# A change to a kernel

A Trainium2 kernel in raw Bass. Each change is traced through the code before it is run; then its result is given, and at the end why.

## The inputs

From the reference program:

~~~python
D_MODEL = 1024
BATCH = 1
SEQ = 512
DEPTH = 2
N_CONV_LAYERS = DEPTH // 2
N_ATTN_LAYERS = DEPTH - N_CONV_LAYERS
CONV_WIDTH = 31
WINDOW_DILATIONS = ((128, 1), (512, 4), (2048, 16))
N_GROUPS = len(WINDOW_DILATIONS)
HEADS_PER_GROUP = 8
HEAD_DIM = 128
GROUP_WIDTH = HEADS_PER_GROUP * HEAD_DIM
Q_WIDTH = N_GROUPS * GROUP_WIDTH
ATTN_OUT_WIDTH = HEADS_PER_GROUP * HEAD_DIM
ATTN_BLOCK = 128
ROPE_THETA = 500000.0
ROT_DIM = HEAD_DIM // 4
NEG_INF = -1e30
N_EXPERTS = 64
TOP_K = 8
EXPERT_DIM = 256
SHARED_DIM = 256
ROUTED_SCALE = 2.5
MOE_ROWS = 128
DEEPNORM_ALPHA = (2.0 * DEPTH) ** 0.25
DEEPNORM_BETA = (8.0 * DEPTH) ** -0.25
LN_EPS = 1e-5
kernel_name = "yoco_conformer_dilated_attn_moe"
_drawn_inputs = setup_inputs
def setup_inputs(seed: int = 0) -> dict:
    key = jax.random.key(seed)
    ks = iter(jax.random.split(key, 32))
    f32 = jnp.float32
    def nrm(shape, scale):
        return jax.random.normal(next(ks), shape, f32) * scale
    D = D_MODEL
    nA, nB = N_CONV_LAYERS, N_ATTN_LAYERS
    return {
        "x": nrm((BATCH, SEQ, D), 1.0),
        "positions": jnp.broadcast_to(jnp.arange(SEQ, dtype=jnp.int32), (BATCH, SEQ)),
        "ln1_g": 1.0 + nrm((DEPTH, D), 0.02),
        "ln1_b": nrm((DEPTH, D), 0.02),
        "ln2_g": 1.0 + nrm((DEPTH, D), 0.02),
        "ln2_b": nrm((DEPTH, D), 0.02),
        "conv_w_in": nrm((nA, D, 2 * D), D ** -0.5),
        "conv_b_in": nrm((nA, 2 * D), 0.02),
        "conv_w_dw": nrm((nA, CONV_WIDTH, D), CONV_WIDTH ** -0.5),
        "conv_b_dw": nrm((nA, D), 0.02),
        "conv_ln_g": 1.0 + nrm((nA, D), 0.02),
        "conv_ln_b": nrm((nA, D), 0.02),
        "conv_w_out": nrm((nA, D, D), D ** -0.5 * DEEPNORM_BETA),
        "conv_b_out": nrm((nA, D), 0.02),
        "w_kv": nrm((D, 2 * Q_WIDTH), D ** -0.5),
        "attn_w_q": nrm((nB, D, Q_WIDTH), D ** -0.5),
        "attn_w_o": nrm((nB, ATTN_OUT_WIDTH, D), ATTN_OUT_WIDTH ** -0.5 * DEEPNORM_BETA),
        "router_w": nrm((DEPTH, D, N_EXPERTS), D ** -0.5),
        "router_bias": nrm((DEPTH, N_EXPERTS), 0.01),
        "exp_w_gate": nrm((DEPTH, N_EXPERTS, D, EXPERT_DIM), D ** -0.5),
        "exp_w_up": nrm((DEPTH, N_EXPERTS, D, EXPERT_DIM), D ** -0.5),
        "exp_w_down": nrm((DEPTH, N_EXPERTS, EXPERT_DIM, D), EXPERT_DIM ** -0.5 * DEEPNORM_BETA),
        "sh_w_gate": nrm((DEPTH, D, SHARED_DIM), D ** -0.5),
        "sh_w_up": nrm((DEPTH, D, SHARED_DIM), D ** -0.5),
        "sh_w_down": nrm((DEPTH, SHARED_DIM, D), SHARED_DIM ** -0.5 * DEEPNORM_BETA),
    }
def setup_inputs(seed=0):
    import zlib
    import numpy as np
    out = dict(_drawn_inputs(seed))
    spreads = {}
    factors = {'conv_ln_b': 2.699, 'conv_b_in': 2.946, 'conv_ln_g': 2.91}
    for name, (base, spread) in spreads.items():
        noise = np.random.default_rng([zlib.crc32(name.encode()), seed]).standard_normal(out[name].shape)
        drawn = base * np.exp(spread * noise) if base else spread * noise
        out[name] = __import__('jax').numpy.asarray(drawn.astype(out[name].dtype))
    for name, factor in factors.items():
        out[name] = (out[name] * factor).astype(out[name].dtype)
    return out
~~~

## The kernel

This version passes the check below. Parts that the changes do not touch are left out, as marked.

~~~python
from contextlib import ExitStack
import numpy as np
import concourse.bass as bass
from concourse import mybir
F32 = mybir.dt.float32
I32 = mybir.dt.int32
U32 = mybir.dt.uint32
F32R = mybir.dt.float32r
ALU = mybir.AluOpType
ACT = mybir.ActivationFunctionType
AXX = mybir.AxisListType.X
P = 128
D = 1024
KT = D // P
T = 512
NT = T // P
# ... lines 17 to 19 left out
QW = 3 * D
# ... lines 21 to 24 left out
NB = E + OVER
CH = 2048
SLOTS = 6
PIECES = 3
ALPHA = float(4.0 ** 0.25)
EPS = 1e-5
NEG = -1e30
QSCALE = float(128 ** -0.5)
ROUTED_SCALE = 2.5
MAGIC = 12582912.0
TWO_PI = (6.28125, 0.0019350051879882812, 3.0198280420415554e-07)
PI_LO = 3.1415925
def build(nc, x, positions, ln1_g, ln1_b, ln2_g, ln2_b, conv_w_in, conv_b_in, conv_w_dw, conv_b_dw,
# ... lines 38 to 44 stand in the diff
    with ctx:
        def sb(name, shape, dt=F32):
            return ctx.enter_context(nc.sbuf_tensor(name, shape, dt))
        def sem(name):
            return ctx.enter_context(nc.semaphore(name))
        ident = sb("ident", [P, P])
        before = sb("before", [P, P])
        ones = sb("ones", [P, P])
        inv_d = sb("inv_d", [P, P])
# ... lines 54 to 57 left out
        imod = sb("imod", [P, P], I32)
        RW = sb("RW", [P, 2, KT, E])
        RB = sb("RB", [P, 2, E])
        LNG = sb("LNG", [P, D])
        LNB = sb("LNB", [P, D])
        cosT = sb("cosT", [32, T])
        sinT = sb("sinT", [32, T])
# ... lines 65 to 67 left out
        IDX = sb("IDX", [P, NB], U32)
        GTAB = sb("GTAB", [P, NB])
        IDXG = sb("IDXG", [P, 2], U32)
        IDXS = sb("IDXS", [P, 2], U32)
        base1 = sb("base1", [P, E])
        over_c = sb("over_c", [P, E])
        erow = sb("erow", [1, NB], I32)
# ... lines 75 to 83 left out
        extra = sb("extra", [1, 1], I32)
        etmp = sb("etmp", [32, 2], I32)
# ... lines 86 to 88 left out
        s8i = sb("s8i", [P, NT * 8], I32)
        b8i = sb("b8i", [P, NT * 8], I32)
        p8i = sb("p8i", [P, NT * 8], I32)
# ... lines 92 to 108 left out
        X, XT, BIG, W = lay_out([("X", [NT, D], F32),
                                 ("XT", [KT, T], F32),
                                 ("BIG", [23552], F32),
                                 ("W", [SLOTS, CH], F32)])
        WL0, WL1, WH, XL, _, XH = lay_out([("WL0", [2, CH], F32R), ("WL1", [2, CH], F32R), ("WH", [2, 2, CH], F32R),
                                           ("XL", [2, D], F32R), ("to_XH", [15616 - 10240], F32), ("XH", [2, D], F32R)])
        WL = (WL0, WL1)
        _, XTH, _, RAW, PH, PL, XTL = lay_out([("to_XTH", [NT, D], F32), ("XTH", [KT, T], F32R), ("to_RAW", [23552], F32),
                                               ("RAW", [PIECES, D], F32), ("PH", [PIECES, D], F32R),
                                               ("PL", [PIECES, D], F32R), ("XTL", [KT, T], F32R)])
        sb("all_layouts", [P, 2 * NT * D + 23552 + 3 * PIECES * D + KT * T])
        def big(at, *shape):
            n = int(np.prod(shape))
            ap = BIG[:, at:at + n]
            if len(shape) == 2:
                return ap.rearrange("p (a b) -> p a b", a=shape[0])
            if len(shape) == 3:
                return ap.rearrange("p (a b c) -> p a b c", a=shape[0], b=shape[1])
            return ap
        HALO = TAPS - 1
        HP = big(0, KT, HALO + T)
        Y = big(4352, KT, T)
        SG = big(8448, 2, T)
        SQ = big(9472, 2, T)
        RS = big(10496, T)
        DWR = BIG[0:TAPS, 11008:11008 + D]
        ROT = BIG[0:32, 16384:16384 + 4 * T].rearrange("p (a b) -> p a b", a=4)
        POSI = BIG[0:32, 18432:18432 + T]
        BOUT = big(15360, D)
        TP = big(18944, 4, T)
        Y2 = big(20992, 4, T)
        V = BIG[:, 0:12288].rearrange("p (g n c) -> p g n c", g=3, n=NT)
        O0 = big(12288, NT, D)
        O12 = big(0, NT, D)
        QT = big(16384, 2, 2, T)
        KTT = big(18432, 2, 2, T)
        PR = big(20480, NT, 256)
        PRT = big(21504, 8, P)
        RT = BIG[0:32, 22528:22528 + 2 * T].rearrange("p (a b) -> p a b", a=2)
        OT = big(4096, HEADS, T)
        SC, BI, BR, MK, GS, GT, SLM = (big(256 * i, NT, E) for i in range(7))
        EQ = BIG[:, 2048:4096].rearrange("p (n j e) -> p n j e", n=NT, j=8)
        EG = BIG[:, 4096:6144].rearrange("p (n j e) -> p n j e", n=NT, j=8)
        SLs = big(7424, 2, F)
        UPs = big(7936, 2, F)
        HSs = big(8448, 2, F)
        HTs = big(8960, 2, F)
# ... lines 156 to 161 stand in the diff
        SLm = big(19712, 2, F)
        Hm = big(20224, 2, F)
        HTm = big(20736, 2, F)
        s_vec, s_posd, s_zero = sem("vec_loaded"), sem("pos_loaded"), sem("zeros_stored")
        s_xin = [sem(f"x_loaded{n}") for n in range(NT)]
        s_rw = sem("router_loaded")
        s_gb = sem("ln_vectors_loaded")
        s_w = [sem(f"chunk{i}_loaded") for i in range(SLOTS)]
        s_cst = sem("constants_ready")
# ... lines 171 to 178 left out
        s_mu, s_yc, s_sq, s_vm = sem("mean_ready"), sem("centred"), sem("squared"), sem("variance_steps")
        s_std, s_t, s_z = sem("conv_std"), sem("conv_normed"), sem("conv_silu")
        s_mix = [sem(f"mix{i}_product") for i in range(2)]
        s_res = sem("residual_added")
        s_nvar, s_nstd, s_norm = sem("norm_variance"), sem("norm_std"), sem("norm_out")
        s_xr = [sem(f"xrows_stored{i}") for i in range(2)]
        s_rt = sem("router_logits")
        s_sc = sem("router_scores")
        s_mk = sem("router_mask")
# ... lines 188 to 195 stand in the diff
        s_ssl = [sem(f"shared_silu{i}") for i in range(2)]
        s_sh = [sem(f"shared_hidden{i}") for i in range(2)]
        s_sht = [sem(f"shared_hidden_T{i}") for i in range(2)]
        s_she = [sem(f"shared_hidden_T_copied{i}") for i in range(2)]
        s_sy = [sem(f"shared_product{i}") for i in range(2)]
        s_sye = [sem(f"shared_out{i}") for i in range(2)]
        s_ax = [sem("acc_low_tile"), sem("acc_high_tile")]
        s_acc = [[sem(f"acc_stored{i}_{k}") for k in range(2)] for i in range(2)]
        s_xg0 = [sem(f"gather_cleared{i}") for i in range(2)]
        s_mw = [[sem(f"expert_w{i}_{k}") for k in range(SLOTS)] for i in range(2)]
        s_ga = [[sem(f"gathered{i}_{k}") for k in range(2)] for i in range(2)]
        s_tx = [sem(f"gather_transposed{i}") for i in range(2)]
        s_xh = [sem(f"rows_high{i}") for i in range(2)]
        s_xl = [sem(f"rows_low{i}") for i in range(2)]
        s_wh = [sem(f"weights_high{i}") for i in range(2)]
        s_wl = [sem(f"weights_low{i}") for i in range(2)]
        s_gu = [sem(f"gate_up{i}") for i in range(2)]
        s_sl = [sem(f"expert_silu{i}") for i in range(2)]
        s_hd = [sem(f"expert_hidden{i}") for i in range(2)]
        s_ht = [sem(f"hidden_transposed{i}") for i in range(2)]
        s_he = [sem(f"hidden_T_copied{i}") for i in range(2)]
# ... lines 217 to 223 stand in the diff
        s_s, s_m, s_p = sem("scores_ready"), sem("row_max_ready"), sem("probs_ready")
        s_pt, s_pte = sem("probs_transposed"), sem("probs_T_copied")
        s_o, s_oe = sem("pv_product"), sem("pv_copied")
        s_st0, s_st1 = sem("stats_out"), sem("stats_in")
        s_ic = [sem(f"indices_copied{i}") for i in range(2)]
        s_go = sem("indirect_dmas_released")
        s_veh = sem("v_copied_odd")
        s_dve_w = sem("mix_exponents")
        s_wexp, s_wts = sem("mix_exp"), sem("mix_weighted")
# ... lines 233 to 255 left out
        for i, (key, src, k, freed) in enumerate(order):
            if i == n_first:
                freed_first = list(owner)
                for g in range(3):
                    for hf in range(2):
                        at = QW + g * D + hf * 512
                        pieces += [w_kv[2 * P * q:2 * P * (q + 1), at:at + 512].rearrange("(k p) n -> p k n", p=P)
                                   for q in range(4)]
                for h, g in [(h, 0) for h in range(HEADS)] + [(h, g) for h in range(HEADS) for g in (1, 2)]:
                    at = g * D + h * P
# ... lines 266 to 292 left out
        def _(sp):
# ... lines 294 to 298 left out
            def ln_vectors(r):
# ... lines 300 to 302 left out
                sp.dma_start(LNG[:, :], g[r // 2:r // 2 + 1, :].broadcast_to([P, D])).then_inc(s_gb, 16)
                sp.dma_start(LNB[:, :], b[r // 2:r // 2 + 1, :].broadcast_to([P, D])).then_inc(s_gb, 16)
            def store_xrows(l):
                for n in range(NT):
                    sp.wait_ge(s_norm, 2 * NT * l + n + 1)
                    sp.dma_start(xrows[n * P:(n + 1) * P, :], X[:, n, :]).then_inc(s_xr[l], 16)
            def moe(l):
                freed = freed_first if l == 0 else freed_last
                def load(slot, e):
                    s, c = slot // 3, slot % 3
                    if c < 2:
                        src = (exp_w_gate, exp_w_up)[c][l, bass.ds(e, 1)].rearrange("e (p k) n -> p (e k) n", p=P)
                        dst = W[:, slot, :].rearrange("p (k n) -> p k n", k=KT)
                    else:
                        src = exp_w_down[l, bass.ds(e, 1)].rearrange("e (k p) n -> p (e k) n", p=P)
                        dst = W[:, slot, :].rearrange("p (k n) -> p k n", k=2)
                    sp.dma_start(dst, src).then_inc(s_mw[l][slot], 16)
                def store_acc(n):
                    sp.wait_ge(s_ax[n // 2], 2 * l + n % 2 + 1)
                    sp.dma_start(acc[n * P:(n + 1) * P, :], AXB[:, n % 2, :]).then_inc(s_acc[l][n % 2], 16)
# ... lines 323 to 337 left out
                n = sp.value_load(extra[0:1, 0:1], min_val=0, max_val=OVER // 2) + E // 2
                def load_gate_up(b, s):
                    e = sp.value_load(erow[0:1, bass.ds(b, 1)], min_val=0, max_val=E - 1)
# ... lines 341 to 343 left out
                def load_down(b, s):
                    e = sp.value_load(erow[0:1, bass.ds(b, 1)], min_val=0, max_val=E - 1)
                    sp.wait_ge(s_yd[l], b - 1)
                    load(3 * s + 2, e)
                load_gate_up(2, 0)
                with sp.Fori(0, n - 2) as it:
                    load_gate_up(it * 2 + 3, 1)
                    load_down(it * 2 + 2, 0)
                    load_gate_up(it * 2 + 4, 0)
                    load_down(it * 2 + 3, 1)
# ... lines 354 to 363 stand in the diff
                sp.dma_start(vec_rows[at:at + k, :], v.rearrange("a (k p) -> (a k) p", p=P)).then_inc(s_vec, 16)
            sp.dma_start(DWR, conv_w_dw[0]).then_inc(s_vec, 16)
            for n in range(NT):
                sp.dma_start(X[:, n, :], x[0, n * P:(n + 1) * P, :]).then_inc(s_xin[n], 16)
            load_chunk(0)
            load_chunk(1)
            sp.dma_start(POSI.bitcast(I32), positions.broadcast_to([32, T])).then_inc(s_posd, 16)
            sp.dma_start(invf[:, :], inv_freq).then_inc(s_posd, 16)
            for i in range(2, 6):
                load_chunk(i)
            sp.dma_start(BOUT, conv_b_out.broadcast_to([P, D])).then_inc(s_gb, 16)
            ln_vectors(0)
            for l in range(2):
# ... lines 377 to 383 stand in the diff
            ln_vectors(1)
            n0 = moe(0)
            sp.wait_ge(s_yd[0], n0 * 2)
            for j, src in enumerate(pieces):
                if j == PIECES:
                    ln_vectors(2)
                if j >= PIECES:
                    sp.wait_ge(s_pl, j - PIECES + 1)
                sp.dma_start(RAW[:, j % PIECES, :].rearrange("p (k n) -> p k n", k=src.shape[1]), src).then_inc(piece_at[j][0], 16)
# ... lines 393 to 399 left out
            sp.dma_start(statP[:, 0, :, :], stat_ex[0].rearrange("(i j) c -> i j c", j=NT)).then_inc(s_st1, 16)
            sp.dma_start(statN[:, 1, :, :], stat_ex[1].rearrange("(n p) c -> p n c", p=P)).then_inc(s_st1, 16)
            for i in range(n_first + SLOTS, len(plan)):
                load_chunk(i)
            store_xrows(1)
            ln_vectors(3)
            moe(1)
            for n in range(NT):
# ... lines 408 to 414 stand in the diff
            def link(ins):
                chain[0] += 1
                ins.then_inc(s_pool, 1)
                pool.wait_ge(s_pool, chain[0])
            pool.memset(XG[:, 0, :], 0.0)
            pool.memset(ones[:, :], 1.0)
            pool.memset(inv_d[:, :], 1.0 / D)
            pool.memset(eps[:, :], EPS)
# ... lines 423 to 430 left out
            pool.iota(pcol[:, 1:2], [[0, 1]], base=T + 1, channel_multiplier=1, allow_small_or_imprecise_dtypes=True)
# ... lines 432 to 452 left out
                pool.affine_select(out=mask_far[:, h * P:(h + 1) * P], in_=mask_far[:, h * P:(h + 1) * P],
                                   compare_op=ALU.is_ge, fill=NEG, base=0, pattern=[[-1, P]],
                                   channel_multiplier=1).then_inc(s_cst, 1)
            for j in range(KT):
                for w in range(1, POOL_TAPS):
                    i = j * POOL_TAPS + w
                    pool.wait_ge(s_tp, i + 1)
                    pool.tensor_tensor(Y[:, j, :], Y[:, j, :], TP[:, i % 4, :], ALU.add).then_inc(s_yp, 1)
# ... lines 461 to 467 stand in the diff
                    if n >= 2:
                        pool.wait_ge(s_sht[l], n - 1)
                    pool.tensor_tensor(HSs[:, n % 2, :], SLs[:, n % 2, :], UPs[:, n % 2, :], ALU.mult).then_inc(s_sh[l], 1)
                    if n in (1, 2):
                        mix_in(l, n - 1)
# ... lines 473 to 540 stand in the diff
                pool.tensor_tensor(AXB[:, n % 2, :], AXB[:, n % 2, :], YS[:, n % 2, :], ALU.add).then_inc(s_ax[0], 1)
            moe(0)
            moe(1)
        @block.scalar
        def _(act):
            A = nc.scalar.activation
            def xt_low(q):
                n = q % NT
                act.wait_ge(s_xps, q + 1)
# ... lines 550 to 564 left out
            def moe(l):
# ... lines 566 to 587 left out
                n = act.value_load(extra[0:1, 0:1], min_val=0, max_val=OVER // 2) + E // 2
                act.wait_ge(s_ax[1], 2 * l + 2)
                act.wait_ge(s_xr[l], 16 * NT)
                def rows_high(b, s):
                    act.wait_ge(s_tx[l], b + 1)
                    A(XH[:, s, :], PS[:, 0:2, :].rearrange("p a t -> p (a t)"), ACT.Copy).then_inc(s_xh[l], 1)
                def weights_high(b, s, it):
                    for c in range(2):
                        act.wait_ge(s_mw[l][3 * s + c], it * 16 + 16)
                        A(WH[:, s, c, :], W[:, 3 * s + c, :], ACT.Copy).then_inc(s_wh[l], 1)
# ... lines 598 to 607 stand in the diff
                        weights_high(b + 2, s, it + 1)
                    if more or s == 0:
# ... lines 610 to 616 stand in the diff
                silu(0, 0)
                step(0, 0, 0, True)
                step(1, 1, 0, True)
# ... lines 620 to 627 stand in the diff
            for n in range(NT):
                xt_low(n)
            act.wait_ge(s_vev, 2)
            for j in range(KT):
                act.wait_ge(s_ag, j + 1)
                if j >= 2:
                    act.wait_ge(s_h, j - 1)
                A(SG[:, j % 2, :], PS[:, 2 + j % 2, :], ACT.Sigmoid, bias=vecT[:, 8 + j:9 + j]).then_inc(s_sg, 1)
                act.wait_ge(s_h, j + 1)
                for w in range(POOL_TAPS):
                    i = j * POOL_TAPS + w
                    tap, weight = HP[:, j, w:w + T], dwT[:, j, w:w + 1]
# ... lines 640 to 727 left out
        def _(dve):
            v = nc.vector
            chain = [0]
            def link(ins):
                chain[0] += 1
                ins.then_inc(s_dve, 1)
                dve.wait_ge(s_dve, chain[0])
# ... lines 735 to 746 left out
            def norm_round(r):
                dve.wait_ge(s_gb, 16 + 32 * (r + 1))
                for n in range(NT):
                    if r % 2 == 0:
                        l = r // 2
                        dve.wait_ge(s_mix[l], n + 1)
                        b = 2 * (n % 2)
                        link(v.scalar_tensor_tensor(X[:, n, :].rearrange("p (a b) -> p a b", a=2),
                                                    X[:, n, :].rearrange("p (a b) -> p a b", a=2), ALPHA,
                                                    PS[:, b:b + 2, :], ALU.mult, ALU.add))
# ... lines 757 to 763 stand in the diff
                    v.bn_aggr(mv[:, :], bns[:, :, :]).then_inc(s_nvar, 1)
                    dve.wait_ge(s_nstd, NT * r + n + 1)
                    link(v.reciprocal(rstd1[:, :], std1[:, :]))
                    link(v.scalar_tensor_tensor(X[:, n, :], X[:, n, :], mv[:, 0:1], LNG[:, :], ALU.subtract, ALU.mult))
                    v.scalar_tensor_tensor(X[:, n, :], X[:, n, :], rstd1[:, :], LNB[:, :], ALU.mult, ALU.add).then_inc(s_norm, 1)
                    if r < 3 and n >= 1:
                        xt_high(NT * (r + 1) + n - 1)
                if r < 3:
                    xt_high(NT * (r + 1) + NT - 1)
            def route(l):
# ... lines 774 to 776 left out
                rb = RB[:, l:l + 1, :].broadcast_to([P, NT, E])
                link(v.tensor_tensor(BI, SC, rb, ALU.add))
# ... lines 779 to 786 left out
                link(v.tensor_tensor(GS, SC, MK, ALU.mult))
                link(v.tensor_reduce(gsum[:, :], GS, AXX, ALU.add))
                link(v.reciprocal(grec[:, :], gsum[:, :]))
                link(v.tensor_scalar(grec[:, :], grec[:, :], ROUTED_SCALE, None, ALU.mult))
                link(v.tensor_tensor(GT, GS, grec[:, :].unsqueeze(2).broadcast_to([P, NT, E]), ALU.mult))
# ... lines 792 to 795 left out
                link(v.tensor_tensor(cnt[:, 3:4], cnt[:, 0:1], cnt[:, 1:2], ALU.add))
                link(v.tensor_tensor(cnt[:, 3:4], cnt[:, 3:4], cnt[:, 2:3], ALU.add))
                v.tensor_scalar(cntB[:, :], ones[0:E, :], cnt[:, 3:4], None, ALU.mult).then_inc(s_cb, 1)
                dve.wait_ge(s_ob, l + 1)
                link(v.tensor_copy(obs[:, :], PS[:, 2, 128:129 + E]))
                link(v.scalar_tensor_tensor(delta[:, :], obs[:, 0:E], float(P), over_c[:, :], ALU.mult, ALU.add))
                pos = PS[:, 1, 0:256].rearrange("p (n e) -> p n e", n=NT)
                link(v.scalar_tensor_tensor(SLM, pos, float(P), delta[:, :].unsqueeze(1).broadcast_to([P, NT, E]),
                                            ALU.is_ge, ALU.mult))
                link(v.tensor_tensor(SLM, SLM, pos, ALU.add))
                link(v.tensor_tensor(SLM, SLM, base1[:, :].unsqueeze(1).broadcast_to([P, NT, E]), ALU.add))
                link(v.tensor_tensor(SLM, SLM, MK, ALU.mult))
# ... lines 808 to 810 left out
                for n in range(NT):
                    last = v.tensor_tensor(EQ[:, n], SLM[:, n:n + 1, :].broadcast_to([P, 8, E]),
                                           s8[:, n, :].unsqueeze(2).broadcast_to([P, 8, E]), ALU.is_equal)
                link(last)
                for n in range(NT):
                    last = v.tensor_tensor(EG[:, n], EQ[:, n], GT[:, n:n + 1, :].broadcast_to([P, 8, E]), ALU.mult)
                link(last)
                link(v.tensor_reduce(g8[:, :, :], EG, AXX, ALU.add))
                s8f = s8[:, :, :].rearrange("p n j -> p (n j)")
                link(v.tensor_scalar(s8i[:, :], s8f, -1.0, None, ALU.add))
                v.tensor_scalar(b8i[:, :], s8i[:, :], 7, None, ALU.logical_shift_right)
                link(v.tensor_scalar(p8i[:, :], s8i[:, :], 127, None, ALU.bitwise_and))
                v.tensor_copy(b8[:, :], b8i[:, :])
# ... lines 824 to 830 stand in the diff
                                         b8n.broadcast_to([P, 8, NB]), ALU.is_equal))
                    v.tensor_tensor(PJ[:, s], iota_f[:, :].unsqueeze(1).broadcast_to([P, 8, P]),
                                    p8n.broadcast_to([P, 8, P]), ALU.is_equal)
# ... lines 834 to 840 stand in the diff
                link(v.tensor_scalar(scratch[0:1, 2:3], scratch[0:1, 1:2], 0.0, None, ALU.add))
# ... lines 842 to 848 stand in the diff
                link(v.tensor_copy(GTAB[:, :], PS[:, 0, 256 + NB:256 + 2 * NB]))
                v.tensor_scalar(IDX[:, :], tabf[:, :], -1.0, None, ALU.add).then_inc(s_tab, 1)
            def moe(l):
                route(l)
                dve.wait_ge(s_tab, 2 * l + 2)
                for m in (2, 3):
                    dve.wait_ge(s_sye[l], 2 * m + 2)
                    dve.wait_ge(s_acc[l][m % 2], 16)
                    v.scalar_tensor_tensor(AXB[:, m % 2, :], X[:, m, :], ALPHA, YS[:, m % 2, :],
                                           ALU.mult, ALU.add).then_inc(s_ax[1], 1)
                n = dve.value_load(extra[0:1, 0:1], min_val=0, max_val=OVER // 2) + E // 2
# ... lines 860 to 867 left out
                        dve.wait_ge(s_wh[l], b * 2 + 1 + c)
                        v.tensor_tensor(WL[s][:, c, :], W[:, 3 * s + c, :], WH[:, s, c, :].bitcast(F32),
                                        ALU.subtract).then_inc(s_wl[l], 1)
                def hidden(b, s):
                    dve.wait_ge(s_sl[l], b + 1)
                    if not (isinstance(b, int) and b < 2):
                        dve.wait_ge(s_ht[l], b - 1)
                    v.scalar_tensor_tensor(Hm[:, s, :], SLm[:, s, :], GTAB[:, bass.ds(b, 1)], PS[:, 3 + s, F:2 * F],
                                           ALU.mult, ALU.mult).then_inc(s_hd[l], 1)
# ... lines 877 to 888 stand in the diff
                    if more or s == 0:
# ... lines 890 to 907 stand in the diff
            link(v.tensor_scalar(imod[:, :], imod[:, :], 3, None, ALU.bitwise_and))
            v.tensor_scalar(mask_far[:, P:256], imod[:, :], 0.0, NEG, ALU.not_equal, ALU.mult).then_inc(s_ang, 1)
            dve.wait_ge(s_posd, 32)
            link(v.tensor_copy(ROT[:, 2, :], POSI.bitcast(I32)))
            link(v.tensor_scalar(ROT[:, 2, :], ROT[:, 2, :], invf[:, :], None, ALU.mult))
            link(v.tensor_scalar(ROT[:, 3, :], ROT[:, 2, :], float(1.0 / (2.0 * np.pi)), None, ALU.mult))
            link(v.tensor_scalar(ROT[:, 3, :], ROT[:, 3, :], MAGIC, None, ALU.add))
            link(v.tensor_scalar(ROT[:, 3, :], ROT[:, 3, :], MAGIC, None, ALU.subtract))
            for c in TWO_PI:
                link(v.scalar_tensor_tensor(ROT[:, 2, :], ROT[:, 3, :], -c, ROT[:, 2, :], ALU.mult, ALU.add))
            v.tensor_scalar(ROT[:, 0, :], ROT[:, 2, :], -PI_LO, PI_LO, ALU.max, ALU.min).then_inc(s_ang, 1)
            link(v.tensor_scalar(ROT[:, 1, :], ROT[:, 2, :], float(np.pi / 2), None, ALU.add))
            link(v.tensor_scalar(ROT[:, 3, :], ROT[:, 1, :], float(np.pi), float(-2.0 * np.pi), ALU.is_gt, ALU.mult))
            link(v.tensor_tensor(ROT[:, 1, :], ROT[:, 1, :], ROT[:, 3, :], ALU.add))
# ... lines 922 to 924 left out
            def glu(j):
                dve.wait_ge(s_sg, j + 1)
                v.scalar_tensor_tensor(HP[:, j, HALO:], PS[:, j % 2, :], vecT[:, j:j + 1], SG[:, j % 2, :],
                                       ALU.add, ALU.mult).then_inc(s_h, 1)
            def join(j):
                dve.wait_ge(s_yp, (j + 1) * (POOL_TAPS - 1))
                v.tensor_tensor(Y[:, j, :], Y[:, j, :], Y2[:, 2 * (j % 2), :], ALU.add).then_inc(s_y, 1)
            for j in range(KT):
# ... lines 933 to 936 left out
                for w in range(POOL_TAPS, TAPS):
                    to = Y2[:, 2 * (j % 2) + (w - POOL_TAPS) % 2, :]
                    tap, weight = HP[:, j, w:w + T], dwT[:, j, w:w + 1]
# ... lines 940 to 942 left out
                    if w < POOL_TAPS + 2:
                        v.tensor_scalar(to, tap, weight, None, ALU.mult).then_inc(s_dve, 1)
                    else:
                        v.scalar_tensor_tensor(to, tap, weight, to, ALU.mult, ALU.add).then_inc(s_dve, 1)
# ... lines 947 to 949 left out
                link(v.tensor_tensor(Y2[:, 2 * (j % 2), :], Y2[:, 2 * (j % 2), :], Y2[:, 2 * (j % 2) + 1, :], ALU.add))
# ... lines 951 to 957 left out
            for j in range(KT):
                dve.wait_ge(s_sq, KT)
                v.tensor_tensor(Y[:, j, :], Y[:, j, :], RS, ALU.mult).then_inc(s_t, 1)
# ... lines 961 to 964 left out
            link(v.tensor_scalar(sinT[:, :], sinT[:, :], sgn[:, :], None, ALU.mult))
# ... lines 966 to 980 left out
            def rotate(i, g, par, item):
                swap = list(range(16, 32)) + list(range(16))
                for w, dst in enumerate((QT, KTT)):
# ... lines 984 to 999 left out
                    link(v.tensor_tensor(r1, srcv, cs, ALU.mult))
                    link(v.tensor_tensor(r0, r0, sn, ALU.mult))
                    v.tensor_tensor(src, RT[:, 0, :], RT[:, 1, :], ALU.add).then_inc(s_rot, 1)
            def row_max(u):
# ... lines 1004 to 1007 left out
                if u < 8:
                    v.tensor_tensor(S[:, 0, :], S[:, 0, :], mask_first[:, :], ALU.add)
                    link(v.tensor_tensor(S[:, 1:4, :], S[:, 1:4, :], mask_near[:, :].unsqueeze(1).broadcast_to([P, 3, 256]),
                                         ALU.add))
                else:
                    link(v.tensor_tensor(S, S, mask_far[:, :].unsqueeze(1).broadcast_to([P, 4, 256]), ALU.add))
                link(v.tensor_reduce(mx[:, :], S, AXX, ALU.max))
                v.tensor_scalar(st[:, :, h], mx[:, :], -QSCALE, None, ALU.mult).then_inc(s_m, 1)
# ... lines 1016 to 1036 left out
            for d, st in enumerate((statN, statP)):
                dve.wait_ge(s_wexp, 2 * d + 2)
                for k in range(2):
                    last = v.tensor_tensor(wt[:, d, 2 + k], wt[:, d, k], st[:, k, :, HEADS:2 * HEADS], ALU.mult)
                link(last)
                link(v.tensor_tensor(wt[:, d, 2], wt[:, d, 2], wt[:, d, 3], ALU.add))
                link(v.reciprocal(wt[:, d, 2], wt[:, d, 2]))
                link(v.tensor_tensor(wt[:, d, 3], wt[:, d, d], wt[:, d, 2], ALU.mult))
            for d, o in enumerate((O0, O12)):
                for n in range(NT):
                    on = o[:, n, :].rearrange("p (h c) -> p h c", h=HEADS)
                    v.tensor_tensor(on, on, wt[:, d, 3, n, :].unsqueeze(2).broadcast_to([P, HEADS, P]),
                                    ALU.mult).then_inc(s_wts, 1)
            dve.wait_ge(s_otn, 2 * NT)
            for n in range(NT):
                for hf in range(2):
# ... lines 1053 to 1056 left out
                    v.tensor_tensor(dst, dst, src, ALU.add).then_inc(s_ote, 1)
# ... lines 1058 to 1061 left out
        def _(pe):
            mm = nc.tensor.matmul
            def x_T(q):
                r, n = q // NT, q % NT
                if r == 0:
                    pe.wait_ge(s_xin[n], 16)
# ... lines 1068 to 1072 left out
                for k in range(KT):
                    last = nc.tensor.transpose(PS[:, 4 + 2 * (n % 2) + k // 4, (k % 4) * P:(k % 4 + 1) * P],
                                               X[:, n, k * P:(k + 1) * P], ident[:, :])
# ... lines 1076 to 1105 left out
            def moe(l):
# ... lines 1107 to 1141 left out
                for n in range(NT):
                    last = mm(PS[0:E, 2, 0:2], MK[:, n, :], ones[:, 0:2], start=(n == 0), stop=(n == NT - 1))
                last.then_inc(s_pos, 1)
                sh_gate_up(1)
                pe.wait_ge(s_cb, l + 1)
                mm(PS[:, 2, 128:128 + E], cntB[:, :], before[0:E, 0:E], start=True, stop=True)
                mm(PS[:, 2, 128 + E:130 + E], cntB[:, :], ones[0:E, 0:2], start=True, stop=True).then_inc(s_ob, 1)
                sh_down(0)
                sh_gate_up(2)
# ... lines 1151 to 1161 stand in the diff
                pe.wait_ge(s_sye[l], 2 * NT)
                n = pe.value_load(extra[0:1, 0:1], min_val=0, max_val=OVER // 2) + E // 2
                def rows_T(b, s, it):
                    pe.wait_ge(s_ga[l][s], it * 16 + 16)
                    if not (isinstance(b, int) and b == 0):
                        pe.wait_ge(s_xl[l], b)
                    for k in range(KT):
                        last = nc.tensor.transpose(PS[:, k // 4, (k % 4) * P:(k % 4 + 1) * P],
                                                   XG[:, s, :].rearrange("p (c k) -> p k c", k=KT)[:, k, :], ident[:, :])
                    last.then_inc(s_tx[l], 1)
                def gate_up(b, s):
                    pe.wait_ge(s_xl[l], b + 1)
                    pe.wait_ge(s_wl[l], b * 2 + 2)
                    if not (isinstance(b, int) and b < 2):
# ... lines 1176 to 1183 left out
                def hidden_T(b, s):
                    pe.wait_ge(s_hd[l], b + 1)
                    if not (isinstance(b, int) and b == 0):
# ... lines 1187 to 1190 left out
                def down_proj(b, s, it):
                    pe.wait_ge(s_he[l], b + 1)
                    pe.wait_ge(s_mw[l][3 * s + 2], it * 16 + 16)
                    if not (isinstance(b, int) and b == 0):
# ... lines 1195 to 1202 left out
                def step(b, s, it, more):
                    hidden_T(b, s)
                    if more or s == 0:
                        gate_up(b + 1, 1 - s)
                    if more:
                        rows_T(b + 2, s, it + 1)
                    down_proj(b, s, it)
# ... lines 1210 to 1212 left out
                step(0, 0, 0, True)
                step(1, 1, 0, True)
                with pe.Fori(1, n - 1) as it:
                    step(it * 2, 0, it, True)
                    step(it * 2 + 1, 1, it, True)
                step(n * 2 - 2, 0, n - 1, False)
                step(n * 2 - 1, 1, n - 1, False)
# ... lines 1220 to 1353 left out
def kernel(**inputs):
# ... lines 1355 to 1358 left out
    for name in _INS:
        a = np.ascontiguousarray(inputs[name])
        arrays[f"in_{name}"] = a
        args.append(nc.dram_tensor(f"in_{name}", a.shape, mybir.dt.from_np(a.dtype), kind="ExternalInput").ap())
    freq = np.float32(500000.0) ** (-np.arange(16, dtype=np.float32) * np.float32(2.0) / np.float32(32.0))
    arrays["inv_freq"] = np.concatenate([freq, freq]).astype(np.float32).reshape(32, 1)
    args.append(nc.dram_tensor("inv_freq", (32, 1), F32, kind="ExternalInput").ap())
    args.append(nc.dram_tensor("out", (1, T, D), F32, kind="ExternalOutput").ap())
# ... lines 1367 to 1369 left out
~~~

## The check

Each version is built for the chip and then run in the instruction-level simulator with its race detector on. The run must end, and the outputs must be finite and agree with the reference within bounds. A version can fail by a data race, a semaphore race, a deadlock, NaN or inf, wrong values, a read of memory that it has not written, or a refusal by the build. The simulator fills memory that was never written with NaN and refuses most reads of bytes that still belong to an earlier tile.

## Change 1, to the kernel above

~~~diff
--- before.py
+++ after.py
@@ -38,7 +38,8 @@
           conv_ln_g, conv_ln_b, conv_w_out, conv_b_out, w_kv, attn_w_q, attn_w_o, router_w, router_bias,
           exp_w_gate, exp_w_up, exp_w_down, sh_w_gate, sh_w_up, sh_w_down, inv_freq, out):
     xrows = nc.dram_tensor("xrows", [T, D], F32, kind="Internal").ap()
-    acc = nc.dram_tensor("acc", [T + P, D], F32, kind="Internal").ap()
+    acc = nc.dram_tensor("acc", [T, D], F32, kind="Internal").ap()
+    acc_odd = [nc.dram_tensor(f"acc_odd{i}", [T, D], F32, kind="Internal").ap() for i in range(2)]
     etab = nc.dram_tensor("etab", [2, OVER], I32, kind="Internal").ap()
     stat_ex = nc.dram_tensor("stat_ex", [2, T, 2 * HEADS], F32, kind="Internal").ap()
     ctx = ExitStack()
@@ -156,6 +157,7 @@
         YS = big(9472, 2, D)
         AXB = big(11520, 2, D)
         XG = big(13568, 2, D)
+        XO = big(13568, NT, D)
         YB = big(17664, 2, D)
         PJ = BIG[:, 17664:19712].rearrange("p (s j q) -> p s j q", s=2, j=8)
         RR = BIG[:, 19712:22784].rearrange("p (s j b) -> p s j b", s=2, j=8)
@@ -188,8 +190,8 @@
         s_pos = sem("ranks_ready")
         s_cb = sem("counts_spread")
         s_ob = sem("overflow_bases")
-        s_pj = [sem(f"onehots{i}") for i in range(2)]
-        s_tb = [sem(f"table_steps{i}") for i in range(2)]
+        s_pj = sem("onehots")
+        s_tb = sem("table_steps")
         s_tab = sem("tables_ready")
         s_et, s_er = sem("etab_stored"), sem("erow_loaded")
         s_sgu = [sem(f"shared_gate_up{i}") for i in range(2)]
@@ -217,7 +219,7 @@
         s_yd = [sem(f"expert_out{i}") for i in range(2)]
         s_ya = [sem(f"expert_out_low_copied{i}") for i in range(2)]
         s_yv = [sem(f"expert_out_high_copied{i}") for i in range(2)]
-        s_scat = [sem(f"scattered{i}") for i in range(2)]
+        s_scat = [[sem(f"scattered{i}_{k}") for k in range(2)] for i in range(2)]
         s_ph, s_pl = sem("piece_high"), sem("piece_low")
         s_v, s_ve = sem("v_product"), sem("v_copied")
         s_qk, s_qke, s_rot, s_rots = sem("qk_product"), sem("qk_copied"), sem("qk_rotated"), sem("qk_shuffled")
@@ -354,10 +356,11 @@
                 load_gate_up(n * 2 - 1, 1)
                 load_down(n * 2 - 2, 0)
                 load_down(n * 2 - 1, 1)
+                sp.wait_ge(s_scat[l][0], n * 16)
+                sp.wait_ge(s_scat[l][1], n * 16)
                 for t in range(NT):
-                    if t == 0:
-                        sp.wait_ge(s_scat[l], n * 32)
                     sp.dma_start(X[:, t, :], acc[t * P:(t + 1) * P, :]).then_inc(s_xin[t], 16)
+                    sp.dma_start(XO[:, t, :], acc_odd[l][t * P:(t + 1) * P, :]).then_inc(s_xin[t], 16)
                 return n
             for row, (v, k) in enumerate(((conv_b_in, 16), (conv_b_dw, 8), (conv_ln_g, 8), (conv_ln_b, 8))):
                 at = (0, 16, 24, 32)[row]
@@ -377,7 +380,9 @@
                 sp.dma_start(RW[:, l, :, :], router_w[l].rearrange("(k p) e -> p k e", p=P)).then_inc(s_rw, 16)
                 sp.dma_start(RB[:, l, :], router_bias[l:l + 1, :].broadcast_to([P, E])).then_inc(s_rw, 16)
             sp.wait_ge(s_cst, 1)
-            sp.dma_start(acc[T:T + P, :], XG[:, 0, :]).then_inc(s_zero, 16)
+            for l in range(2):
+                sp.dma_start(acc_odd[l].rearrange("(n p) d -> p n d", p=P),
+                             XG[:, 0:1, :].broadcast_to([P, NT, D])).then_inc(s_zero, 16)
             for i in range(6, n_first):
                 load_chunk(i)
             store_xrows(0)
@@ -408,7 +413,7 @@
                 sp.wait_ge(s_norm, 3 * NT + n + 1)
                 sp.dma_start(out[0, n * P:(n + 1) * P, :], X[:, n, :]).then_inc(s_out, 16)
             sp.wait_ge(s_out, 16 * NT)
-            sp.wait_ge(s_zero, 16)
+            sp.wait_ge(s_zero, 32)
         @block.gpsimd
         def _(pool):
             chain = [0]
@@ -461,7 +466,7 @@
                     pool.wait_ge(s_yp, j * (POOL_TAPS - 1) + w)
             def moe(l):
                 pool.wait_ge(s_norm, 2 * NT * l + NT)
-                pool.wait_ge(s_zero, 16)
+                pool.wait_ge(s_zero, 32)
                 link(pool.memset(XG[:, 0:2, :], 0.0))
                 for n in range(NT):
                     pool.wait_ge(s_ssl[l], 2 * n + 2)
@@ -473,68 +478,43 @@
                 pool.wait_ge(s_tab, 2 * l + 2)
                 pool.wait_ge(s_xr[l], 16 * NT)
                 n = pool.value_load(extra[0:1, 0:1], min_val=0, max_val=OVER // 2) + E // 2
-                def some_slots(b):
-                    return [pool.value_load(IDX[i:i + 1, bass.ds(b, 1)].bitcast(I32), min_val=0, max_val=T + P)
-                            for i in (48, 64, 80, 96)]
-                def by_size(slots, rows):
-                    slot48, slot64, slot80, slot96 = slots
-                    with pool.If(slot64 < T):
-                        with pool.If(slot96 < T):
-                            rows(P)
-                        with pool.Else():
-                            with pool.If(slot80 < T):
-                                rows(96)
-                            with pool.Else():
-                                rows(80)
-                            pool.sem_inc(s_go, 1)
-                        pool.sem_inc(s_go, 1)
-                    with pool.Else():
-                        with pool.If(slot48 < T):
-                            rows(64)
-                        with pool.Else():
-                            rows(48)
-                        pool.sem_inc(s_go, 1)
                 def gather(b, s):
-                    slots = some_slots(b)
                     pool.tensor_copy(IDXG[:, s:s + 1], IDX[:, bass.ds(b, 1)]).then_inc(s_ic[l], 1)
                     pool.wait_ge(s_ic[l], b + 1 if isinstance(b, int) and b < 3 else b * 2 - 2)
                     pool.sem_inc(s_go, 1)
-                    def rows(r):
-                        pool.indirect_dma_start(XG[0:r, s, :], None, xrows,
-                                                bass.IndirectOffsetOnAxis(IDXG[0:r, s:s + 1], axis=0),
-                                                bounds_check=T - 1, oob_is_err=False).then_inc(s_ga[l][s], 16)
-                    by_size(slots, rows)
-                def scatter(b, s, copies):
-                    slots = some_slots(b)
+                    pool.indirect_dma_start(XG[:, s, :], None, xrows, bass.IndirectOffsetOnAxis(IDXG[:, s:s + 1], axis=0),
+                                            bounds_check=T - 1, oob_is_err=False).then_inc(s_ga[l][s], 16)
+                def scatter(b, s, it, copies):
+                    if not (isinstance(b, int) and b < 2):
+                        pool.wait_ge(s_scat[l][s], it * 16)
+                        pool.sem_inc(s_go, 1)
                     pool.tensor_copy(IDXS[:, s:s + 1], IDX[:, bass.ds(b, 1)]).then_inc(s_ic[l], 1)
                     pool.wait_ge(s_ic[l], copies)
                     pool.wait_ge(s_ya[l], b + 1)
                     pool.wait_ge(s_yv[l], b + 1)
-                    if not (isinstance(b, int) and b == 0):
-                        pool.wait_ge(s_scat[l], b * 16)
                     pool.sem_inc(s_go, 1)
-                    def rows(r):
-                        pool.indirect_dma_start(acc, bass.IndirectOffsetOnAxis(IDXS[0:r, s:s + 1], axis=0), YB[0:r, s, :],
-                                                None, compute_op=ALU.add).then_inc(s_scat[l], 16)
-                    by_size(slots, rows)
+                    pool.indirect_dma_start((acc, acc_odd[l])[s], bass.IndirectOffsetOnAxis(IDXS[:, s:s + 1], axis=0),
+                                            YB[:, s, :], None, bounds_check=T - 1, oob_is_err=False,
+                                            compute_op=ALU.add).then_inc(s_scat[l][s], 16)
                 gather(0, 0)
                 gather(1, 1)
                 pool.wait_ge(s_tx[l], 1)
                 gather(2, 0)
                 for k in range(2):
                     pool.wait_ge(s_acc[l][k], 16 * NT // 2)
-                def step(b, s):
+                def step(b, s, it):
                     pool.wait_ge(s_tx[l], b + 2)
                     gather(b + 3, 1 - s)
-                    scatter(b, s, b * 2 + 5)
-                step(0, 0)
-                step(1, 1)
+                    scatter(b, s, it, b * 2 + 5)
+                step(0, 0, 0)
+                step(1, 1, 0)
                 with pool.Fori(1, n - 2) as it:
-                    step(it * 2, 0)
-                    step(it * 2 + 1, 1)
-                step(n * 2 - 4, 0)
-                for k in range(3):
-                    scatter(n * 2 - 3 + k, (1 + k) % 2, n * 4 - 2 + k)
+                    step(it * 2, 0, it)
+                    step(it * 2 + 1, 1, it)
+                step(n * 2 - 4, 0, n - 2)
+                scatter(n * 2 - 3, 1, n - 2, n * 4 - 2)
+                scatter(n * 2 - 2, 0, n - 1, n * 4 - 1)
+                scatter(n * 2 - 1, 1, n - 1, n * 4)
             def mix_in(l, n):
                 link(pool.tensor_scalar(AXB[:, n % 2, :], X[:, n, :], ALPHA, None, ALU.mult))
                 pool.wait_ge(s_sye[l], 2 * n + 2)
@@ -598,10 +578,10 @@
                 def silu(b, s):
                     act.wait_ge(s_gu[l], b + 1)
                     A(SLm[:, s, :], PS[:, 3 + s, 0:F], ACT.Silu).then_inc(s_sl[l], 1)
-                def out_low(b, s):
+                def out_low(b, s, it):
                     act.wait_ge(s_yd[l], b + 1)
                     if not (isinstance(b, int) and b < 2):
-                        act.wait_ge(s_scat[l], (b - 1) * 16)
+                        act.wait_ge(s_scat[l][s], it * 16)
                     A(YB[:, s, 0:512], PS[:, 5, :], ACT.Copy).then_inc(s_ya[l], 1)
                 def step(b, s, it, more):
                     if more:
@@ -610,7 +590,7 @@
                         silu(b + 1, 1 - s)
                     if more:
                         rows_high(b + 2, s)
-                    out_low(b, s)
+                    out_low(b, s, it)
                 for s in range(2):
                     rows_high(s, s)
                     weights_high(s, s, 0)
@@ -620,8 +600,8 @@
                 with act.Fori(1, n - 1) as it:
                     step(it * 2, 0, it, True)
                     step(it * 2 + 1, 1, it, True)
-                step(n * 2 - 2, 0, None, False)
-                step(n * 2 - 1, 1, None, False)
+                step(n * 2 - 2, 0, n - 1, False)
+                step(n * 2 - 1, 1, n - 1, False)
             act.wait_ge(s_vps, 1)
             A(vecT[:, :], PS[:, 0, 0:40], ACT.Copy).then_inc(s_vev, 1)
             A(dwT[:, :, :], PS[:, 1, 0:KT * TAPS].rearrange("p (k t) -> p k t", k=KT), ACT.Copy).then_inc(s_vev, 1)
@@ -757,7 +737,8 @@
                         if l == 0:
                             link(v.tensor_tensor(X[:, n, :], X[:, n, :], BOUT, ALU.add))
                     else:
-                        dve.wait_ge(s_xin[n], 16 * (r // 2 + 2))
+                        dve.wait_ge(s_xin[n], 16 + 32 * (r // 2 + 1))
+                        link(v.tensor_tensor(X[:, n, :], X[:, n, :], XO[:, n, :], ALU.add))
                     for h in range(2):
                         last = v.bn_stats(bns[:, h, :], X[:, n, h * 512:(h + 1) * 512])
                     link(last)
@@ -824,7 +805,7 @@
                 link(v.tensor_copy(p8[:, :], p8i[:, :]))
                 for n in range(NT):
                     if n >= 2:
-                        dve.wait_ge(s_tb[l], n - 1)
+                        dve.wait_ge(s_tb, NT * l + n - 1)
                     s = n % 2
                     b8n, p8n = (a[:, 8 * n:8 * n + 8].unsqueeze(2) for a in (b8, p8))
                     link(v.tensor_tensor(RR[:, s, :, 0:NB], iota_f[:, 0:NB].unsqueeze(1).broadcast_to([P, 8, NB]),
@@ -834,7 +815,7 @@
                     link(v.tensor_tensor(RR[:, s, :, NB:2 * NB], RR[:, s, :, 0:NB],
                                          g8[:, n, :].unsqueeze(2).broadcast_to([P, 8, NB]), ALU.mult))
                     v.tensor_scalar(RR[:, s, :, 0:NB], RR[:, s, :, 0:NB], pcol[:, 2 + n:3 + n], None,
-                                    ALU.mult).then_inc(s_pj[l], 1)
+                                    ALU.mult).then_inc(s_pj, 1)
                 v.tensor_scalar(tabf[0:32, 0:E], obs[0:32, 1:E + 1], pcol[0:32, 0:1], 0.0,
                                 ALU.is_le, ALU.add, accum_out=scratch[0:32, 0:1])
                 link(v.tensor_scalar(scratch[0:1, 1:2], obs[0:1, E:E + 1], 1.0, None, ALU.add))
@@ -842,7 +823,7 @@
                 link(v.tensor_scalar(etmp[:, 1:2], scratch[0:32, 0:1], float(E - 1), None, ALU.min))
                 link(v.tensor_scalar(etmp[0:1, 0:1], scratch[0:1, 2:3], 0.0, None, ALU.add))
                 v.tensor_scalar(extra[0:1, 0:1], etmp[0:1, 0:1], 1, None, ALU.logical_shift_right).then_inc(s_tab, 1)
-                dve.wait_ge(s_tb[l], NT)
+                dve.wait_ge(s_tb, NT * l + NT)
                 link(v.tensor_scalar(tabf[:, :], PS[:, 0, 256:256 + NB], 0.0, pcol[:, 1:2],
                                      ALU.is_equal, ALU.mult))
                 link(v.tensor_tensor(tabf[:, :], tabf[:, :], PS[:, 0, 256:256 + NB], ALU.add))
@@ -877,12 +858,12 @@
                 def hidden_T(b, s):
                     dve.wait_ge(s_ht[l], b + 1)
                     v.tensor_copy(HTm[:, s, :], PS[:, 2, 0:F]).then_inc(s_he[l], 1)
-                def out_high(b, s):
+                def out_high(b, s, it):
                     dve.wait_ge(s_yd[l], b + 1)
                     if not (isinstance(b, int) and b < 2):
-                        dve.wait_ge(s_scat[l], (b - 1) * 16)
+                        dve.wait_ge(s_scat[l][s], it * 16)
                     v.tensor_copy(YB[:, s, 512:D], PS[:, 6, :]).then_inc(s_yv[l], 1)
-                def step(b, s, more):
+                def step(b, s, it, more):
                     hidden_T(b, s)
                     if more:
                         weights_low(b + 2, s)
@@ -890,18 +871,18 @@
                         hidden(b + 1, 1 - s)
                     if more:
                         rows_low(b + 2, s)
-                    out_high(b, s)
+                    out_high(b, s, it)
                 for s in range(2):
                     rows_low(s, s)
                     weights_low(s, s)
                 hidden(0, 0)
-                step(0, 0, True)
-                step(1, 1, True)
+                step(0, 0, 0, True)
+                step(1, 1, 0, True)
                 with dve.Fori(1, n - 1) as it:
-                    step(it * 2, 0, True)
-                    step(it * 2 + 1, 1, True)
-                step(n * 2 - 2, 0, False)
-                step(n * 2 - 1, 1, False)
+                    step(it * 2, 0, it, True)
+                    step(it * 2 + 1, 1, it, True)
+                step(n * 2 - 2, 0, n - 1, False)
+                step(n * 2 - 1, 1, n - 1, False)
             for n in range(NT):
                 xt_high(n)
             dve.wait_ge(s_pool, 1)
@@ -1151,11 +1132,11 @@
                 sh_down(1)
                 sh_gate_up(3)
                 for n in range(NT):
-                    pe.wait_ge(s_pj[l], n + 1)
+                    pe.wait_ge(s_pj, NT * l + n + 1)
                     for j in range(8):
                         last = mm(PS[:, 0, 256:256 + 2 * NB], PJ[:, n % 2, j, :], RR[:, n % 2, j, :],
                                   start=(n == 0 and j == 0), stop=(n == NT - 1 and j == 7))
-                    last.then_inc(s_tb[l], 1)
+                    last.then_inc(s_tb, 1)
                 sh_down(2)
                 sh_down(3)
                 pe.wait_ge(s_tab, 2 * l + 2)
~~~

### Trace

1. The hunks, in order.
- DRAM: `acc` shrinks from T + P to T rows; `acc_odd[0..1]`, each [T, D], are new.
- `XO = big(13568, NT, D)` is a new view of BIG 13568 to 17664.
- `s_pj` and `s_tb` become one semaphore each; `s_scat` becomes [layer][slot].
- SP end of moe: waits on both `s_scat[l]` entries, then X and XO loads on `s_xin[t]`.
- SP start: two zeroing DMAs into `acc_odd`; the `s_zero` thresholds rise from 16 to 32.
- Pool: the size branches go, the gather covers 128 rows, the scatter alternates targets and drops rows past T-1.
- ACT and DVE: `out_low` and `out_high` wait on `s_scat[l][s] >= it*16`.
- `norm_round`: new `s_xin` threshold and an add of XO.
- DVE and PE table steps: thresholds `NT * l + ...`.

2. DRAM zeroing. Is the source initialised? `pool.memset(XG[:, 0, :], 0.0)` is the first Pool memset, and SP still waits `s_cst` at 1. The line with the first `s_cst` increment is left out; the source bytes are the ones the old DMA read. `XG[:, 0:1, :].broadcast_to([P, NT, D])` repeats a source, which the Trainium skill's DMA page allows, and the destination `(n p) d -> p n d` names each of the 512 rows once. Two DMAs give 32, and every printed waiter asks for 32, the full count of both. The bytes 13568 to 14592 are next overwritten by `pool.memset(XG[:, 0:2, :], 0.0)`, after `pool.wait_ge(s_zero, 32)`. Y ends at 8448, RS at 11008, DWR at 12032, AXB at 13568, and BOUT starts at 15360, so no printed view touches the source earlier. Both `acc_odd` tensors are zero before any scatter, and layer 1 has its own, so no residue from layer 0 enters.

3. Does XO overwrite live data? The layouts start at one base: X 0 to 4096, XT to 8192, BIG from 8192. In the second layout WL0 and WL1 take 8192 columns, WH is BIG 0 to 8192, XL 8192 to 10240, XH 15616 to 17664. XO therefore covers XG and XH and stops where YB begins. SP issues the XO loads only after `s_scat[l][0] >= n*16` and `s_scat[l][1] >= n*16`. There are 2n blocks, n per parity, so all scatters have landed. The last scatter followed `s_ya` and `s_yv` of block 2n-1, which followed `s_yd`, that is, the PE's down projection, issued after the last transposes and gate/up products. `rows_low` precedes `out_high` on DVE and `rows_high` precedes `out_low` on ACT. No reader or writer of XG or XH remains.

4. Later users of these bytes. BOUT (15360 to 16384) is read only for `l == 0` in round 0, before XO arrives. After layer 0, O0 (12288 to 16384) and QT (16384 to 18432) overlap XO, while V ends at 12288. Could QT be filled while XO[3] is unread? The q/k product spans all T columns, hence the transposes of all four normed tiles; tile 3's `s_norm` comes after its XO add. The projection's own lines are left out, but QT holds that product with T columns per row. In layer 1, `pool.wait_ge(s_norm, 2 * NT * l + NT)` is 12, after round 1, so the XG memset is ordered.

5. `s_xin` counts. The initial load gives 16. Layer 0 adds X and XO: 48. Layer 1: 80. Round 1 waits 16 + 32*(0+1) = 48, round 3 waits 16 + 32*2 = 80. Each is the total of everything issued, so a partial mix of two DMAs cannot meet it. PE's wait for 16 belongs to round 0, before later increments. The new add has two SBUF inputs, both starting at partition 0, so the quadrant hazard does not arise; `link` waits on it before `bn_stats`.

6. Scatter order. scatter(0) and scatter(1) skip the slot wait, go to different tensors, and use different IDXS and YB slots. scatter(2): slot 0, it = 1, waits `s_scat[l][0] >= 16`, scatter(0) done, before rewriting IDXS[:, 0]. scatter(3): slot 1 at 16. Middle trip it = 10: blocks 20 and 21 each wait 160, ten earlier scatters per parity. The loop runs it = 1 to n-3, to block 2n-5. Then block 2n-4 waits (n-2)*16, with evens 0 to 2n-6, n-2 of them; block 2n-3 waits (n-2)*16 for odds; 2n-2 and 2n-1 wait (n-1)*16. All match. The DMA page warns that overlapping accumulates on the same bytes lose additions; the same tensor is met only every second block, and the previous one has delivered its full count. The other pair writes distinct tensors.

7. Initial acc values. Both `s_acc[l][k]` waits (32 each) precede every scatter, so `ALPHA*X + shared` is in place. `acc` in layer 1 is stored after `s_ax`, which follows norm round 2, long after the layer 0 reload.

8. `s_ic` counts. gather 0 to 2 give 3. gather(3) waits 4, scatter(0) 5, gather(4) 6, scatter(1) 7. The step with b = 2n-4 ends at 4n-3; the last three wait 4n-2, 4n-1, 4n. The IDXG slot for block b+3 was last used by b+1, and `s_tx >= b+2` shows that gather landed.

9. Rows without a token. IDX is T+p there (`pcol` base T + 1, then minus 1), so 512 to 639. The scatter now has `bounds_check=T - 1, oob_is_err=False`, so the loss of the dump rows leaves no access outside `acc`. Are unfilled XG rows unwritten or NaN? `memset(XG[:, 0:2, :], 0.0)` clears both slots, and later they hold finite old rows; each slot's output row is dropped. Tokens within one expert's block are distinct, so no repeated destination occurs. Whether this call accepts an add together with a bounds check is not stated; the gather uses the same bounds arguments.

10. YB reuse. `out_low(2, 0, 1)` and `out_high(2, 0, 1)` wait 16: scatter(0) landed. Their last trips, blocks 2n-2 and 2n-1, wait (n-1)*16 on their own parity. Is there a cycle? scatter(b) needs outputs of b and scatter(b-2); outputs of b need only scatter(b-2). gather(b+3) precedes scatter(b) and needs only `s_tx` b+2, which does not depend on scatter(b). No cycle.

11. Table semaphores. DVE at n = 2 waits `NT*l + 1`, at n = 3 `NT*l + 2`, then `NT*l + 4`. PE waits `NT*l + n + 1`, so layer 1 uses 5 to 8. Layer 1's unguarded n = 0, 1 writes come after DVE's own wait for 4 in layer 0. Semaphore total: -2 for `s_pj` and `s_tb`, +2 for `s_scat`, unchanged.

12. Removed branches. They carried data-dependent `s_go` increments, one or two; no printed line waits on `s_go`. IDX reads stay behind `pool.wait_ge(s_tab, 2 * l + 2)`. The sum is even blocks plus odd blocks in fp32, a reordering only.

13. Weighing. No count, overlap or ordering failed. The riskiest new access is the XO load across XG, XH and the later O0 and QT, closed by the two `s_scat` waits before it and by `s_norm` after the add. Remaining doubt lies in builder acceptance of a bounds-checked accumulating scatter. The forecast is a pass.

Verdict before the run: it passes the check (chance of passing: 87 in 100).

### Result

The version passed the check. It also gave the right result on a Trainium2 chip.

## Why change 1 passed

A near version failed with a data race:

~~~text
RaceCondition: Single-core race (core 0)
WRITE(IDXS) without proper synchronization with prior op READ(IDXS) that updates scattered0_0 to 16, but this WRITE only waited on scattered0_0 >= 0.
Prior Instruction I-1149 :  PL DMACopy out=[dt.float32@acc_set:[[1024, 512], [1, 1024]]] in=[dt.float32@BIG_set+17664:[[23552, 128], [1, 1024]], dt.uint32@IDXS_set:[[2, 128], [1, 1]], R[Pool_val_511_1147]] queue=qPoolDynamic mode=Copy oob_is_err=False cce_op=AluOpType.add single_packet=False ant_dge_precooked=False  update:S[scattered0_0]+=16
[cut]
~~~

From that version to this one:

~~~diff
--- before.py
+++ after.py
@@ -486,10 +486,11 @@
                                             bounds_check=T - 1, oob_is_err=False).then_inc(s_ga[l][s], 16)
                 def scatter(b, s, it, copies):
+                    if not (isinstance(b, int) and b < 2):
+                        pool.wait_ge(s_scat[l][s], it * 16)
+                        pool.sem_inc(s_go, 1)
                     pool.tensor_copy(IDXS[:, s:s + 1], IDX[:, bass.ds(b, 1)]).then_inc(s_ic[l], 1)
                     pool.wait_ge(s_ic[l], copies)
                     pool.wait_ge(s_ya[l], b + 1)
                     pool.wait_ge(s_yv[l], b + 1)
-                    if not (isinstance(b, int) and b < 2):
-                        pool.wait_ge(s_scat[l][s], it * 16)
                     pool.sem_inc(s_go, 1)
                     pool.indirect_dma_start((acc, acc_odd[l])[s], bass.IndirectOffsetOnAxis(IDXS[:, s:s + 1], axis=0),
~~~

The easiest place to break was the reuse of an `IDXS` column. The indirect DMA reads its offsets from `IDXS[:, s:s + 1]` while the Pool queue runs on, and scatter(2) refills the column scatter(0) uses.

In the kernel before the change, the scatter wait `pool.wait_ge(s_scat[l], b * 16)` stood after the copy. It still protected `IDXS`: scatter(1) waited for 16, so scatter(0) had landed before scatter(2) copied. Splitting `s_scat` by slot removes that help, because scatter(1) no longer waits for scatter(0).

The near version kept the wait after `pool.tensor_copy(IDXS...)`. Its message names I-1149, the `acc` scatter that reads `IDXS` and brings `scattered0_0` to 16, and a WRITE(IDXS) that waited only on `>= 0`. That write is likely scatter(2)'s copy; the printed part of the message gives no id for it.

The passing version puts `pool.wait_ge(s_scat[l][s], it * 16)` before the copy. For block 2 that is 16, the full count of scatter(0). The rule comes from the message and the code: a compute write over a DMA's operand must wait for that DMA's completion. The DMA page supports the full count as proof of completion. The passing version also ran right on the chip; the near version on a chip is not run.

The trace in hindsight. The forecast was right. Step 6 decided it: scatter(2) waits `s_scat[l][0] >= 16` "before rewriting IDXS[:, 0]", the order the near version lacked. The trace did not note that the old cross-slot wait had protected `IDXS`, though its counts for the new waits recount correctly, up to (n-1)*16 for the last two blocks.

Step 2 rested on a left-out first `s_cst` increment, and step 4 on left-out projection lines. The open doubt in steps 9 and 13, whether the builder takes an add together with a bounds check, is settled by the pass: it was built, simulated and run on the chip.

To carry over. When one completion semaphore shared by alternating scatters is split per slot, recheck each buffer the scatter reads, its index column included: the slot's own scatter must now be known complete before that buffer is refilled, as by the slot's own wait here, since the other slot's wait no longer covers it.
